# A change to a kernel

A Trainium2 kernel in Tile. Each change is traced through the code before it is run; then its result is given, and at the end why.

## The inputs

From the reference program:

~~~python
D_MODEL = 1024
BATCH = 1
SEQ = 1024
DEPTH = 1
DEC_BATCH = 8
DEC_SEQ = 8
PAST_LEN = 8192
PAGE_SIZE = 128
GLA_HEADS = 4
GLA_DK = 64
GLA_DV = 128
GLA_GATE_RANK = 16
GLA_GATE_NORM = 16.0
GLA_CHUNK = 32
MLA_HEADS = 8
MLA_Q_LORA = 256
MLA_KV_LORA = 128
MLA_NOPE = 64
MLA_ROPE = 32
MLA_V = 64
MLA_SCALE = (MLA_NOPE + MLA_ROPE) ** -0.5
ROPE_THETA = 10000.0
Q_BLOCK = 128
D_FF = 2816
CONV_W = 3
PLE_DIM = 256
EPS = 1e-6
NEG = -1e30
IN_SIZES = (GLA_HEADS * GLA_DK, GLA_HEADS * GLA_DK, GLA_HEADS * GLA_DV, GLA_HEADS * GLA_DV,
            GLA_GATE_RANK, MLA_Q_LORA, MLA_KV_LORA, MLA_ROPE)
IN_COLS = sum(IN_SIZES)
MIX_OUT = GLA_HEADS * GLA_DV + MLA_HEADS * MLA_V
kernel_name = "hymba_gla_mla_convffn_ple_step"
~~~

The reference program's inputs, by name, type and shape:

~~~text
x_prompt: float32 [1, 1024, 1024]
x_sample: float32 [8, 8, 1024]
cache_ckv: float32 [1, 640, 128, 128]
cache_krope: float32 [1, 640, 128, 32]
state_gla: float32 [1, 8, 4, 64, 128]
state_conv: float32 [1, 8, 2, 2816]
page_table: int32 [8, 64]
p_prompt: float32 [1, 1, 1024, 256]
p_sample: float32 [1, 8, 8, 256]
g_mix: float32 [1, 1024]
w_in: float32 [1, 1024, 1968]
gla_w_a2: float32 [1, 16, 256]
gla_b_a: float32 [1, 256]
gla_g_out: float32 [1, 128]
mla_g_qa: float32 [1, 256]
mla_w_qup: float32 [1, 256, 768]
mla_g_qn: float32 [1, 64]
mla_g_qr: float32 [1, 32]
mla_g_kva: float32 [1, 128]
mla_g_kr: float32 [1, 32]
mla_w_kvup: float32 [1, 128, 1024]
mla_g_kn: float32 [1, 64]
w_o: float32 [1, 1024, 1024]
g_ffn: float32 [1, 1024]
ffn_w_gate: float32 [1, 1024, 2816]
ffn_w_up: float32 [1, 1024, 2816]
ffn_conv_w: float32 [1, 3, 2816]
ffn_conv_b: float32 [1, 2816]
ffn_w_down: float32 [1, 2816, 1024]
g_ple: float32 [1, 1024]
ple_w_gate: float32 [1, 1024, 1024]
ple_w_proj: float32 [1, 256, 1024]
~~~

## The kernel

This version passes the check below. Parts that the changes do not touch are left out, as marked.

~~~python
from contextlib import ExitStack, nullcontext
import concourse.bass as bass
import concourse.tile as tile
from concourse import bass_isa, mybir
from concourse.masks import make_identity
from concourse._compat import with_exitstack
F32 = mybir.dt.float32
F32R = mybir.dt.float32r
BF16 = mybir.dt.bfloat16
I32 = mybir.dt.int32
AF = mybir.ActivationFunctionType
ALU = mybir.AluOpType
AX = mybir.AxisListType
PSUM = bass.MemoryType.PSUM
DRAM = bass.MemoryType.DRAM
P = 128
D = 1024
T = 1024
NT = 8
# ... lines 20 to 29 left out
NWB = 10
# ... lines 31 to 39 left out
def step_kernel(ctx: ExitStack, tc: tile.TileContext, A):
# ... lines 41 to 79 left out
    doT = dram.tile([D, T], F32, name="doT")
# ... lines 81 to 96 left out
    def split(hi, lo, src, lo_eng=None):
        cast = act.copy(hi, src)
        res = (lo_eng or dve).tensor_tensor(lo, src, hi.bitcast(F32), ALU.subtract)
        return cast.ins, res.ins
    def norm_rows(wk, x, rows, gb, out=None):
        junk = wk.tile([P, D], BF16, tag="sqd", name="junk", bufs=1)
# ... lines 103 to 108 left out
    def transpose_split(ps, xs, rows, put, here=False):
        for c0 in (0, 4):
            pt = ps([P, 4, P], "pt")
            for c in range(4):
                m = pe.transpose(pt[:, c, :rows], xs[:rows, (c0 + c) * P:(c0 + c + 1) * P], ident[:rows, :rows])
                if here and c0 == c == 0:
# ... lines 115 to 117 left out
    def mm3(ps, ah, al, bh, bl, first=True, last=True):
        pe.matmul(ps, ah, bh, start=first, stop=False)
        pe.matmul(ps, ah, bl, start=False, stop=False)
        return pe.matmul(ps, al, bh, start=False, stop=last)
    def wload(wp, src, kc, n, tag, bufs=None, sbufs=2, st=None, lo_eng=None, out=None):
# ... lines 123 to 137 left out
    def fold_rows(wk, ps, n, out, tag, bufs=None):
# ... lines 139 to 157 left out
    cp = ph1.enter_context(tc.tile_pool(name="cp", bufs=1, side="right"))
# ... lines 159 to 162 left out
    def pm(shape, name):
# ... lines 164 to 166 left out
    oL = ctile([P, H, R], F32, "oTm")
    z = {}
    mv = [[cst([P, 576], F32R, f"mv{i}{s}") for s in "hl"] for i in range(2)]
    qbd = [[cst([P, 4, 64], F32R, f"qbd{i}{s}") for s in "hl"] for i in range(2)]
# ... lines 171 to 196 left out
    wk = den.enter_context(tc.tile_pool(name="wk", bufs=2))
    wp = den.enter_context(tc.tile_pool(name="wp", bufs=3))
    xTs = xp.tile([P, 8, P], F32R, name="xTs")
    gmix = xp.tile([P, D], F32, name="gmix")
    w_in = A["w_in"][0]
    def wtile():
        return wp.tile([P, 2 * D], F32R, tag="w", name="w")
# ... lines 204 to 209 left out
    def load_kv():
        hl = [wk.tile([P, 1, D], F32R, tag="xin", name="wkv") for _ in range(2)]
        return [w[:, 0] for w in wload(wp, A["mla_w_kvup"][0], 1, D, "w", sbufs=3, out=hl)]
    def load_mix(c0, lo_eng=pool):
        w = wtile().rearrange("p (k s c) -> p k s c", k=8, s=2)
        hl = wload(wp, w_in[:, c0:c0 + P], 8, P, "w", sbufs=3, lo_eng=lo_eng, out=(w[:, :, 0], w[:, :, 1]))
        return hl + (w,)
    def load_lat(first, lo_eng=pool):
# ... lines 218 to 220 left out
        for k in range(8):
# ... lines 222 to 227 left out
            (lo_eng if k % 2 else dve).tensor_tensor(lo[k], r, h_, ALU.subtract)
# ... lines 229 to 232 left out
        pe.matmul(ps, x, w, start=first, stop=last)
    def proj_sample(w, bank, out=None):
        n = P
        ps = bank([P, 512], "ps_sm")
# ... lines 237 to 246 left out
    def latents(u, rows, tab, cq_out, ckv_out, kr_out):
        junk = wk.tile([P, D], BF16, tag="sqd", name="junk", bufs=1)
# ... lines 249 to 282 left out
    def sample_x():
        x = wk.tile([P, D], F32, tag="xin", name="xin_s")
# ... lines 285 to 287 left out
        transpose_split(pm, x, R, lambda c0: (xTs[:, c0:c0 + 4, 0:R], xTs[:, c0:c0 + 4, R:2 * R]))
    def sample_u(u, w):
        ps = pm([P, 512], "ps_sm")
# ... lines 291 to 294 left out
        pt = pm([P, 512], "pt_us")
# ... lines 296 to 299 left out
    def sample_latents(u):
# ... lines 301 to 304 left out
        pt = pm([P, 4, P], "pt_cqs")
# ... lines 306 to 310 left out
    def sample_weights():
        hl = [cp.tile([P, 8, P], F32R, tag="craw", name="wqe", bufs=3).rearrange("p a c -> p (a c)")[:, 0:768]
# ... lines 313 to 315 left out
        for f in range(2):
            hi = [hl[2 * f][:, k] for k in range(2)]
            lo = [l1[k] if f else hl[1][:, k] for k in range(2)]
# ... lines 319 to 324 left out
    def sample_q(cqT, wq):
        qsum = []
        qs2 = wk.tile([P, D], F32, tag="xin", name="qsum")
        for f in range(2):
            ps = pm([P, 512], "ps_qs")
# ... lines 330 to 336 left out
    def absorb_weights():
        wkr = wk.tile([P, D], F32, tag="xin", name="wkr")
# ... lines 339 to 344 left out
        for c0 in (0, 4):
            pt = pm([P, 4, P], "pt_wk")
# ... lines 347 to 350 left out
    def sample_absorb(q, WkT):
        qT = cp.tile([P, H, R], F32, tag="sn", name="qT_s", bufs=3)[0:64]
        pt = pm([P, H, R], "pt_q")
# ... lines 354 to 356 left out
        ps = pm([P, H, R], "ps_qp")
        for h in range(H):
            pe.matmul(ps[:, h, :], WkT[:, h, :], qT[:, h, :], start=True, stop=True)
        act.activation(qp, ps, AF.Copy, scale=-4.0)
        q4 = wk.tile([P, H, 4, 32], F32, tag="xin", name="q4")[:R]
        dve.tensor_copy(q4, q[:R, :, 64:96].unsqueeze(2).broadcast_to([R, H, 4, 32]))
        pt = pm([P, H, R], "pt_qr")
# ... lines 364 to 370 left out
    def page_indices():
# ... lines 372 to 384 left out
        ps = pm([P, 512], "ps_idx")
# ... lines 386 to 408 left out
    def seq_setup(b):
# ... lines 410 to 414 left out
        for f in range(2):
            pool.tensor_copy(m4[0][:, f], qpv[:, f])
            pool.tensor_tensor(m4[1][:, f], qpv[:, f], m4[0][:, f].bitcast(F32), ALU.subtract)
        for j in range(4):
# ... lines 419 to 422 left out
            pool.tensor_tensor(qb4[1], qv, qb4[0].bitcast(F32), ALU.subtract)
    def rope_scores(o, g0):
# ... lines 425 to 427 left out
        rp = pm([P, 512], "crp")
# ... lines 429 to 435 left out
        sp_ = pm([P, 512], "csr")
# ... lines 437 to 442 left out
    def turn(o, g0):
# ... lines 444 to 446 left out
        tp = (pd if alone else pm)([P, 4, P], "ctp")
# ... lines 448 to 450 left out
        if ahead[0] % 3 == 2:
            cTh, cTl = (z["ct"].tile([P, 4, P], F32R, tag="cT" + k, name="cT" + k, bufs=1) for k in "hl")
        else:
            cTh, cTl = (cp.tile([P, 4, P], F32R, tag="cT" + k, name="cT" + k, bufs=2) for k in "hl")
        split(cTh[:, :gn], cTl[:, :gn], tp[:, :gn])
        turned_c.append((cTh, cTl))
    def pre(blk, o, g0):
# ... lines 458 to 462 left out
        for n, g in groups[len(turned_c):k + 1 + ("fill" in z)]:
            turn(blk[n], g)
# ... lines 465 to 492 left out
    def behind():
        return tc.issue_after(z["chain"]) if "fill" in z and "chain" in z else nullcontext()
# ... lines 495 to 498 left out
    def stage_b(o):
# ... lines 500 to 518 left out
        for c0, c1, src in ((0, 8, o.craw), (8, nt, newc)):
            if c0 < c1:
                act.copy(ch[:, c0:c1, 0:128], src)
                pool.tensor_tensor(ch[:, c0:c1, 128:256], src, ch[:, c0:c1, 0:128].bitcast(F32), ALU.subtract)
    def stage_c1(o):
        nt = o.nt
        sb = o.sn[:, :nt, :]
        mt = pm([P, 512], "mt")
# ... lines 527 to 541 left out
        dve.tensor_tensor(sb, sb, mt[:, P:P + 64].unsqueeze(1).broadcast_to([P, nt, 64]), ALU.subtract)
# ... lines 543 to 545 left out
        pool.tensor_tensor(phl[:, :nt, 64:128], sb, phl[:, :nt, 0:64].bitcast(F32), ALU.subtract)
# ... lines 547 to 552 left out
    def stage_pv(o):
# ... lines 554 to 557 left out
        o.pv = pv = pm([P, 512], "cpv")
        for i in range(nt):
            pe.matmul(pv[:, 0:258], phl[:, i, :], o.ch[:, i, :], start=i == 0, stop=i == nt - 1)
        if (o.b, o.bi) == (NB - 1, 7):
            acc = z["late"][:, 0:258]
# ... lines 563 to 569 left out
    def stage_c2(o):
# ... lines 571 to 574 left out
        if b == NB - 1:
            lo, rl, ol = (z["late"][0:64, c0:c1] for c0, c1 in ((258, 516), (516, 517), (520, 648)))
# ... lines 577 to 587 left out
        pt = pm([P, 512], "pt_ol")
        pe.transpose(pt[:, 0:64], ol, ident[:64, :64])
        act.copy(oL[:, :, b * 8:b * 8 + 8], pt[:, 0:64].rearrange("p (h t) -> p h t", t=8))
    def cache_stream():
        todo = [(b, bi) for b in range(NB) for bi in range(8)]
        N = len(todo)
        blk = {}
        for n in range(2):
            blk[n] = stage_load(*todo[n], n)
        pre(blk, blk[0], 0)
        yield
        for n in range(N + 2):
            z["block"] = n
            if n + 2 < N:
                blk[n + 2] = stage_load(*todo[n + 2], n + 2)
            if n < N:
                pre(blk, blk[n], 4)
                main(blk[n], 0)
            if 0 <= n - 2:
                stage_pv(blk[n - 2])
            if 0 <= n - 1 < N:
                stage_b(blk[n - 1])
            yield
            if n < N:
                if blk[n].nt == 9:
                    pre(blk, blk[n], 8)
                    main(blk[n], 4)
                    pre(blk, blk[n + 1], 0)
                    main(blk[n], 8)
                else:
                    if n + 1 < N:
                        pre(blk, blk[n + 1], 0)
                    main(blk[n], 4)
            if 0 <= n - 1 < N:
                stage_c1(blk[n - 1])
            if 0 <= n - 2:
                stage_c2(blk.pop(n - 2))
            yield
        WvT = z["WvT"].rearrange("p (h c) -> p h c", h=8)
        po = pm([P, H, R], "po_mla")
# ... lines 628 to 630 left out
        z["oTm"] = oTm = ctile([P, 4, P], F32R, "oTm")
        for e in range(2):
            rr = slice(64 * e, 64 * e + 64)
            act.copy(oTm[rr, :, 0:R], pov[:, :, e, :])
            dve.tensor_tensor(oTm[rr, :, R:2 * R], pov[:, :, e, :], oTm[rr, :, 0:R].bitcast(F32), ALU.subtract)
    def prompt_half(hf):
# ... lines 637 to 639 left out
        hs = slice(hf * 512, hf * 512 + 512)
# ... lines 641 to 657 left out
        def load_x():
# ... lines 659 to 661 left out
            else:
                x = wk.tile([P, D], F32, tag="xin", name="xin")
            sp.dma_start(x, A["x_prompt"][0, t * P:(t + 1) * P, :])
            loaded.append(x)
        def next_x(i):
            xs_ = z.setdefault("xs", [])
            room = []
            if i == 2:
                xw = wp.tile([P, 2, D], F32, tag="w", name="xw")
                room = [xw[:, 0], xw[:, 1]]
            elif i == 0:
                room = [wk.tile([P, D], F32, tag="xin", name="xin") for _ in range(2)]
# ... lines 674 to 713 left out
        else:
            xl = [wk.tile([P, D], F32R, tag="xin", name="wlt") for _ in range(2)]
# ... lines 716 to 719 left out
        def gates(G, G0):
# ... lines 721 to 724 left out
            put_gates(G, hs)
# ... lines 726 to 729 left out
        def post(c, st, w, G=None):
            c0 = c * P
            if c < 4:
                sp.dma_start(dgqk[c0:c0 + P, hs], st)
            if hf == 0:
# ... lines 735 to 738 left out
                if c == 11:
                    put_gates(G, hs)
# ... lines 741 to 746 left out
        def rank():
# ... lines 748 to 752 left out
            sp.dma_start(dga[1:17, hs], ga[:16])
            sp.dma_start(dga[0, hs].rearrange("(a b) -> a b", a=4), ones64[0:4])
# ... lines 755 to 884 left out
    def log_gate(g, gaT, rows, wa2):
        ps = pd([P, 512], "ps_z")
# ... lines 887 to 892 left out
        dve.scalar_tensor_tensor(z[:rows], ps[:rows, 0:256], 0.0, e[:rows], ALU.min, ALU.subtract)
# ... lines 894 to 905 left out
        pt = pd([P, 4, P], "pt_go")
# ... lines 907 to 919 left out
    def gla_sample(g, wa2, gout, mq, mk):
# ... lines 921 to 928 left out
        ps = pd([P, 512], "ps_bs")
# ... lines 930 to 943 left out
        dve.tensor_tensor(kev, bl.broadcast_to([P, 16, 8]), b.rearrange("p a (b t) -> p (a b) t", t=8), ALU.subtract)
# ... lines 945 to 960 left out
        at = g.tile([R, 4, R], F32, tag="ats", name="ats", bufs=1)
# ... lines 962 to 978 left out
        pt = pd([P, 512], "pt_ke")
# ... lines 980 to 1002 left out
        at = [g.tile([P, 4, P], F32, tag=f"at{i}", name=f"at{i}", bufs=1) for i in range(2)]
# ... lines 1004 to 1088 left out
    def prompt_attention(ap):
        def load(h):
            ld = {}
            for nm, src, w in (("q", dq, 96), ("k", dk, 96), ("v", dv, 64)):
                t_ = ap.tile([P, NT, w], F32, tag="ld" + nm, name="ld" + nm, bufs=1)
                sp.dma_start(t_, src[:, h * w:(h + 1) * w].rearrange("(t p) c -> p t c", p=P))
                ld[nm] = t_
# ... lines 1096 to 1150 left out
        def values(h, g):
# ... lines 1152 to 1156 left out
            for j in range(nj + 1):
                if j < nj:
# ... lines 1159 to 1172 left out
                    pool.tensor_tensor(pl[:, c0:], p[:, c0:], ph[:, c0:].bitcast(F32), ALU.subtract)
# ... lines 1174 to 1193 left out
                yield w
                w2 = next(y, None)
                if w2 is not None:
                    yield w2
            yield from y
        def prepare(n):
            h, g = divmod(n, 2)
            if g == 0:
                yield from operands(h, ld.pop(h))
                if h + 1 < H:
                    ld[h + 1] = load(h + 1)
            mx = yield from shifts(h, g)
            rows(h, g, mx)
        yield from prepare(0)
        for n in range(2 * H):
            yield from both(values(*divmod(n, 2)), prepare(n + 1) if n + 1 < 2 * H else iter(()))
    cs = cache_stream()
    done = object()
    def dense():
        for hf in range(2):
            z["part"] = 2 * hf
            if hf:
                z["gla"] = gla_weights()
            yield from prompt_half(hf)
        den.close()
        wa2 = const.tile([17, 256], F32, tag="gtile", name="wa2")
        sp.dma_start(wa2[0:1], A["gla_b_a"])
        sp.dma_start(wa2[1:17], A["gla_w_a2"][0])
        with ExitStack() as s2:
            g, g2 = (s2.enter_context(tc.tile_pool(name=nm, bufs=2, reuse_waits="tile")) for nm in ("g", "g2"))
            z["part"] = 4
            sample = gla_sample(g, wa2, *z["gla"])
            for n, w in enumerate(gla_prompt(g2, wa2, *z["gla"])):
                yield w
                if n > GS0:
                    z["part"] = 5
                    w2 = next(sample, None)
                    if w2 is not None:
                        yield w2
            for w in sample:
                yield w
        with ExitStack() as s2:
            ap = s2.enter_context(tc.tile_pool(name="ap", bufs=2, reuse_waits="tile"))
            z["part"] = 6
            yield from prompt_attention(ap)
        z["part"] = 7
        wo_room()
    chunks, wos, wow = {}, {}, {}
    def stage(shape, dt, name):
        return z["sg"].tile(shape, dt, tag="stage", name=name, bufs=3)
    def stg(shape, dt):
        return stage(shape, dt, "stg")
    def fold_tile(shape, dt, name):
        return z["sg"].tile(shape, dt, tag="fd", name=name, bufs=1)
    def wo_rows(c, n):
        hl = [z["wf"].tile([P, 512], F32R, tag=f"s{n}{k}", name=f"s{k}", bufs=2) for k in "hl"]
        raw = stage([P, 512], F32, "oraw")
        sp.dma_start(raw, doT[c * P:(c + 1) * P, n * 512:n * 512 + 512])
        split(*hl, raw)
        wos[c, n] = hl
    def wo_cols(c, f):
        hl = [z["wq"].tile([P, 512], F32R, tag=f"wd{f}{k}", name=f"wd{k}", bufs=2) for k in "hl"]
        raw = stage([P, 512], F32, "wraw")
        sp.dma_start(raw, A["w_o"][0][c * P:(c + 1) * P, f * 512:f * 512 + 512])
        split(*hl, raw)
        wow[c, f] = hl
    def hrows(t):
        return z["hs"] if t == NT else z["h"][t] if isinstance(z["h"], dict) else z["h"][:, t, :]
    def wo_unit(grp, t, f):
        n, tt, cs = t // 4, slice(t % 4 * P, t % 4 * P + P), slice(f * 512, f * 512 + 512)
        ps = pd([P, 512], "ps_dn")
        last = NB * 8 - 1 < z["block"]
        with nullcontext() if last else behind():
            for i, c in enumerate(grp):
                (sh, sl), (wh, wl) = wos[c, n], wow[c, f]
                m = pe.matmul(ps, sh[:, tt], wh, start=i == 0, stop=False)
                if i == 0 and last:
                    tc.keep_in_program_order(m)
                pe.matmul(ps, sh[:, tt], wl, start=False, stop=False)
                m = pe.matmul(ps, sl[:, tt], wh, start=False, stop=i == len(grp) - 1)
# ... lines 1274 to 1291 stand in the diff
        rows = P if t < NT else R
        x = hrows(t)
        s0, s1 = (z["ss"][:rows, 2 * t + f:2 * t + f + 1] for f in range(2))
        for f, s_ in enumerate((s0, s1)):
            junk = z["junk"].tile([P, 512], BF16, tag="junk", name="junk")
            act.activation(junk[:rows], x[:, f * 512:f * 512 + 512], AF.Square, scale=1.0 / 32.0, accum_out=s_)
        pool.tensor_scalar(s0, s0, s1, EPS, ALU.add, ALU.add)
        pool.tensor_tensor(z["rs"][:rows, t:t + 1], s0, mhalf[:rows, 0:1], ALU.pow)
    def xnorm(t, xn, eng):
        rows = P if t < NT else R
        x = hrows(t)
        r = z["rs"][:rows, t:t + 1]
        if eng is dve:
            dve.scalar_tensor_tensor(xn[:rows], x, r, z["gb"][:rows], ALU.mult, ALU.mult)
        else:
            act.activation(xn[:rows], x, AF.Copy, scale=r)
            pool.tensor_tensor(xn[:rows], xn[:rows], z["gb"][:rows], ALU.mult)
    def conv_state():
        cvec = stage([88, P], F32, "cvec")
        sp.dma_start(cvec[0:66], A["ffn_conv_w"][0].rearrange("j (f p) -> (j f) p", p=P))
        sp.dma_start(cvec[66:88], A["ffn_conv_b"][0].rearrange("(f p) -> f p", p=P))
        pt = pd([P, 512], "pt_cv")
        pe.transpose(pt[:, 0:88], cvec, ident[:88, :88])
        convT = z["convT"] = z["fx"].tile([P, 88], F32, name="convT")
        act.copy(convT, pt[:, 0:88])
        prev = z["fx"].tile([P, 352], F32, name="prev")
        scv = A["state_conv"][0].rearrange("b j (f p) -> (b j f) p", p=P)
        for c0 in range(0, 352, P):
            n = min(P, 352 - c0)
            sc = stage([P, P], F32, "sc")
            sp.dma_start(sc[:n], scv[c0:c0 + n])
            pt = pd([P, 512], "pt_sc")
            pe.transpose(pt[:, 0:n], sc[:n], ident[:n, :n])
            act.copy(prev[:, c0:c0 + n], pt[:, 0:n])
        z["prv"] = prev.rearrange("p (b j f) -> p f b j", b=8, j=2)
        z["cout"] = z["fx"].tile([P, 18, NF], F32, name="cout")
    def residual(hp, by_tile=False):
        if by_tile:
            z["h"] = {t: hp.tile([P, D], F32, name=f"h{t}") for t in order[:2]}
            z["hs"] = z["fx"].tile([R, D], F32, name="hs")
        else:
            z["h"] = hp.tile([P, NT, D], F32, name="h")
        z["gb"] = hp.tile([P, D], F32, name="gb")
        z["ss"] = hp.tile([P, 2 * NT + 2], F32, name="ss")
        z["rs"] = hp.tile([P, NT + 1], F32, name="rs")
        z["junk"] = hp
        hp.tile([P, 512], BF16, tag="junk", name="junk")
        if by_tile:
            z["h"].update({t: hp.tile([P, D], F32, name=f"h{t}") for t in order[2:]})
    def opened(nm, bufs=1, **kw):
        s = ctx.enter_context(ExitStack())
        z[nm] = s.enter_context(tc.tile_pool(name=nm, bufs=bufs, reuse_waits="tile", **kw))
        return s
    def gain(nm):
        sp.dma_start(z["gb"], A[nm][0].partition_broadcast(P))
    room = {}
    order = (6, 7, 0, 3, 1, 4, 2, 5)
    def wo_room():
        opened("fx")
        room["hp"] = opened("hp")
        residual(z["hp"], True)
        room["wq"] = opened("wq", 2)
        room["fb"] = opened("fb")
        z["late"], z["WvT"] = (z["fb"].tile([P, n], F32, name=nm) for nm, n in (("late", 648), ("WvT", 512)))
        room["wf"] = opened("wf", 2)
        room["ct"] = opened("ct")
        room["sg"] = opened("sg")
    def wo_units():
        for g in range(3):
            grp = (2 * g, 2 * g + 1)
            f0 = g % 2
            quarters = ((0, f0), (0, 1 - f0), (1, 1 - f0), (1, f0))
            for q, (n, f) in enumerate(quarters):
                if g == 0 and q == 0:
                    for ld, x in ((wo_rows, 0), (wo_cols, 0)):
                        for c in grp:
                            ld(c, x)
                    for t in range(NT):
                        sp.dma_start(hrows(t), A["x_prompt"][0, t * P:(t + 1) * P, :])
                        if t == 3:
                            for ld, x in ((wo_cols, 1), (wo_rows, 1)):
                                for c in grp:
                                    ld(c, x)
                    sp.dma_start(z["hs"], A["x_sample"].rearrange("b t d -> (b t) d"))
                    yield
                for t in range(4 * n, 4 * n + 4):
                    wo_unit(grp, t, f)
                    if q == 2 and t == 4 and g < 2:
                        for e in range(2):
                            down_sample([(oTg[:, c], wow[c, e]) for c in grp], pd, e)
                    yield
                nx = (grp[0] + 2, grp[1] + 2)
                for c in nx:
                    if q == 1:
                        wo_rows(c, 0)
                    elif q == 2:
                        wo_cols(c, 1 - f0)
                    elif q == 3:
                        wo_cols(c, f0)
                        wo_rows(c, 1)
            if g == 0:
                conv_state()
                gain("g_ffn")
                sp.dma_start(z["WvT"].rearrange("p (h c) -> p h c", h=8),
                             A["mla_w_kvup"][0].rearrange("p (h c) -> p h c", c=P)[:, :, 64:128])
        for t in order:
            for f in range(2):
                wo_unit((6, 7), t, f)
                if f:
                    normed(t)
                yield
    dhp, dhs = dram.tile([T, D], F32, name="dhp"), dram.tile([R, D], F32, name="dhs")
    dh = [dhp[t * P:(t + 1) * P, :] for t in range(NT)] + [dhs]
    ds = [dram.tile([P, T], F32, name=f"ds{f}") for f in range(NF)]
    def normed(t):
        row_scale(t)
        x = hrows(t)
        act.dma_start(dh[t], x)
        xnorm(t, x, pool if VIAP >> t & 1 else dve)
    def fill(n):
        for _ in range(n):
            z["units"] += next(z["fill"], done) is None
    dn = dense()
    live_c, live_d, ncache, due, tdense = True, True, 0, 0.0, 0.0
    while next(dn) >= 0:
        pass
    while live_c or live_d:
        if live_c and (not live_d or due <= tdense):
            due += 4.4 * PACE[z["part"]]
            live_c = next(cs, done) is not done
            ncache += 1
        else:
            w = next(dn, done)
            live_d = w is not done
            tdense += w if live_d else 0.0
            if not live_d:
                z["fill"], z["units"], z["slot"] = wo_units(), 0, 0
                fill(1)
                print("cache steps at the end of dense", ncache)
    convT, prv, cout = (z[k] for k in ("convT", "prv", "cout"))
    ph1.close()
    psT = ctx.enter_context(tc.tile_pool(name="psT", bufs=2, space=PSUM, reuse_waits="tile"))
    def p2t(shape, name):
        return psT.tile(shape, F32, tag="t", name=name)
    def p2(shape, name):
        return psT.tile(shape, F32, tag="b", name=name, bufs=1)
    turn = [3]
    def both(shape, name):
        turn[0] = (turn[0] + 1) % 6
        return (pd, pm, pd, pm, pd, p2)[turn[0]](shape, name)
    tw = opened("tw")
    w45 = [wload(z["tw"], A["w_o"][0][c * P:(c + 1) * P, :], 1, D, "w45", 2, 3, stg) for c in (4, 5)]
    NP = 384
    NR = T - 2 * NP + R
    rx = opened("xhl", side="right")
    xb = {nm: [z["xhl"].tile([P, 4, NP], F32R, name=f"x{nm}{s}") for s in "hl"] for nm in ("t2", "t1", "22", "21", "11")}
    xr = [z["xhl"].tile([P, 8, NR], F32R, name=f"xr{s}") for s in "hl"]
    def turned_rest(t):
        rows = P if t < NT else R
        pc = slice((t - 6) * P, (t - 6) * P + rows)
        transpose_split(p2t, hrows(t), rows, lambda c0: tuple(x[:, c0:c0 + 4, pc] for x in xr), t == NT)
    def quarter(t, f):
        return hrows(t)[:, f * 512:f * 512 + 512].rearrange("p (k n) -> p k n", n=P)
    def put(t, nm, src, eng):
        return split(*(x[:, :, t * P:(t + 1) * P] for x in xb[nm]), src, eng)
    def turned_pair(t):
        pt = {}
        for nm, bank, rows, k0 in (("11", p2t, t, 0), ("12", pd, t + 3, 0), ("22", pd, t + 3, 4), ("21", p2t, t, 4)):
            pt[nm] = bank([P, 4, P], "pt")
            for k in range(4):
# ... lines 1462 to 1468 stand in the diff
        z["x21"] = put(t, "21", pt["21"], dve)[1]
        pool.tensor_tensor(t3, t2, b11, ALU.subtract)
        dve.tensor_tensor(b11, pt["21"], t2, ALU.subtract)
        put(t, "t2", t2, pool)
        put(t, "t1", t1, dve)
    def last_sums(t):
        put(t, "t3", quarter(t + 3, 1), pool)
        put(t, "t4", quarter(t, 0), dve)
    wgu = {}
    def wstage():
        return z["fw"].tile([P, 4, P], F32, tag="st", name="st", bufs=6)
    ring = [0]
    def wroom():
        i = ring[0] % NWB
        ring[0] += 1
        where, n = (z["fw"], 4) if i < 4 else (z["fv"], NWB - 4)
        return [where.tile([P, 4, P], F32R, tag="w" + s, name="w" + s, bufs=n) for s in "hl"]
    def block(src, lo_eng, hl=None):
        hl = hl or wroom()
        z["blk"] = split(*hl, src, lo_eng)
        return hl
    def ff_weights(f):
        for _ in weight_parts(f):
            pass
    def weight_parts(f):
        fs = slice(f * P, (f + 1) * P)
        raw, hl = [], wroom()
        for nm in ("ffn_w_gate", "ffn_w_up"):
            for i in range(2):
                r = wstage()
                sp.dma_start(r, A[nm][0][i * 512:(i + 1) * 512, fs].rearrange("(k p) c -> p k c", p=P))
                raw.append(r)
        g0, g1, u0, u1 = raw
        s1, s2 = wstage(), wstage()
        w = wgu[f] = {}
        w["g0"] = block(g0, dve, hl)
        w["g1"] = block(g1, dve)
        yield
        pool.tensor_tensor(s1, u0, u1, ALU.add)
        pool.tensor_tensor(s2, s1, g0, ALU.subtract)
# ... lines 1509 to 1520 stand in the diff
            for k in range(4):
                mm3(ps[:, :NR], w[nm][0][:, k], w[nm][1][:, k], xr[0][:, 4 * i + k], xr[1][:, 4 * i + k],
                    i == k == 0, i == 1 and k == 3)
        return ps
    def tmp(nm):
        return z["tp"].tile([P, NP], F32, tag=nm, name=nm, bufs=2 if nm == "v" else 1)
    acc_s = []
    late = []
    wds = {}
    def sample_weights(f, half):
        raw = z["tp"].tile([P, 512], F32, tag="wr", name="wr", bufs=1)
        sp.dma_start(raw, A["ffn_w_down"][0][f * P:(f + 1) * P, half * 512:half * 512 + 512])
        wds[f, half] = [z["tp"].tile([P, 512], F32R, tag="wd" + s, name="wd" + s, bufs=2) for s in "hl"]
        split(*wds[f, half], raw, dve)
    def sample_rows(f, half):
        if f == 0:
            acc_s.append(p2t([P, 512], "ps_ds"))
        for i, w_ in enumerate(wds.pop((f, half))):
            pe.matmul(acc_s[half], chunks[f], w_, start=f == 0 and i == 0, stop=f == NF - 1 and i == 1)
    def ff_chunk(f):
        tp = z["tp"]
        w = wgu.pop(f)
        a = tp.tile([P, 2 + T + 80], F32, tag=f"a{f % 2}", name="a", bufs=1)
        a_s = a[:, 2 + T:].rearrange("p (b t) -> p b t", t=10)
        cv = tp.tile([P, NTOK], F32, tag=f"cv{f % 2}", name="cv", bufs=1)
        cvs = cv[:, T:].rearrange("p (b t) -> p b t", t=8)
        w3 = [convT[:, j * NF + f:j * NF + f + 1] for j in range(4)]
        def conv(n0, n1):
            dve.tensor_scalar(cv[:, n0:n1], a[:, n0:n1], w3[0], w3[3], ALU.mult, ALU.add)
            for j in (1, 2):
                dve.scalar_tensor_tensor(cv[:, n0:n1], a[:, n0 + j:n1 + j], w3[j], cv[:, n0:n1], ALU.mult, ALU.add)
        def product(wn, xn):
            ps = both([P, 512], "ps_gu")[:, :NP]
            for k in range(4):
                mm3(ps, w[wn][0][:, k], w[wn][1][:, k], xb[xn][0][:, k], xb[xn][1][:, k], k == 0, k == 3)
            return ps
        pool.memset(a[:, 0:2], 0.0)
        pool.tensor_copy(a_s[:, :, 0:2], prv[:, f])
        m1, m2 = product("g0", "11"), product("g1", "21")
        v, q, m5c = tmp("v"), tmp("q"), tmp("m5")
        act.copy(v, m1)
        dve.tensor_tensor(a[:, 2:2 + NP], m2, v, ALU.add)
        def gate_rest():
            pg = rest(w, ("g0", "g1"), both)
            act.copy(a[:, 2 + 2 * NP:2 + T], pg[:, :T - 2 * NP])
            act.copy(a_s[:, :, 2:10], pg[:, T - 2 * NP:NR].rearrange("p (b t) -> p b t", t=8))
        if f:
            gate_rest()
        if f + 1 < NF:
            ff_weights(f + 1)
        conv(0, NP)
        act.activation(cv[:, 0:NP], cv[:, 0:NP], AF.Silu)
        m6 = product("s2", "t2")
        dve.tensor_tensor(v, m6, v, ALU.add)
        if late:
            sample_rows(late[0], 0)
        sample_weights(f, 0)
        m5 = product("s1", "t1")
        act.copy(m5c, m5)
        dve.tensor_tensor(q, m5, v, ALU.add)
        if f == NF - 1:
            sample_rows(late.pop(0), 1)
            sample_weights(f, 1)
        m3 = product("s4", "22")
        dve.tensor_tensor(a[:, 2 + NP:2 + 2 * NP], m3, q, ALU.add)
        ss_ = tp.tile([P, P], F32R, tag="ssm", name="ssm", bufs=2)
        last = f == NF - 1
        def up_rest():
            return rest(w, ("u0", "u1"), both)
        def convolved():
            conv(NP, T)
            dve.tensor_scalar(cvs, a_s[:, :, 0:8], w3[0], w3[3], ALU.mult, ALU.add)
            for j in (1, 2):
                dve.scalar_tensor_tensor(cvs, a_s[:, :, j:j + 8], w3[j], cvs, ALU.mult, ALU.add)
            pool.tensor_copy(cout[:, 0:2, f], a[:, T:T + 2])
            pool.tensor_copy(cout[:, 2:18, f].rearrange("p (b j) -> p b j", j=2), a_s[:, :, 8:10])
            act.activation(cv[:, NP:], cv[:, NP:], AF.Silu)
        def gated_rest(pu):
            dve.tensor_tensor(cv[:, 2 * NP:], cv[:, 2 * NP:], pu[:, :NR], ALU.mult)
            if last:
                dve.tensor_copy(ss_[:, 0:R], cv[:, T:])
            else:
                act.copy(ss_[:, 0:R], cv[:, T:])
            dve.tensor_tensor(ss_[:, R:2 * R], cv[:, T:], ss_[:, 0:R].bitcast(F32), ALU.subtract)
        if last:
            pu = up_rest()
            convolved()
            gated_rest(pu)
        m7 = product("s3", "t3")
        dve.tensor_tensor(v, m7, v, ALU.add)
        pool.tensor_tensor(m5c, m5c, v, ALU.add)
        if late:
            sample_rows(late.pop(0), 1)
        if not last:
            sample_weights(f, 1)
        m4 = product("u1", "t4")
        dve.tensor_tensor(v, m4, v, ALU.add)
        if not f:
            turned_rest(NT)
            gate_rest()
        if not last:
            pu = up_rest()
        pool.tensor_tensor(cv[:, 0:NP], cv[:, 0:NP], v, ALU.mult)
        if not last:
            convolved()
        pool.tensor_tensor(cv[:, NP:2 * NP], cv[:, NP:2 * NP], m5c, ALU.mult)
        if not last:
            gated_rest(pu)
        (pool if last else sp).dma_start(ds[f], cv[:, 0:T])
        chunks[f] = ss_
        late.append(f)
    for _ in z["fill"]:
        pass
    turned_rest(6)
    turned_rest(7)
    for t in range(3):
# ... lines 1637 to 1643 stand in the diff
    rx2 = opened("xh2", side="right")
    xb.update({nm: [z["xh2"].tile([P, 4, NP], F32R, name=f"x{nm}{s}") for s in "hl"] for nm in ("t4", "t3")})
    fw = opened("fw", side="right")
# ... lines 1647 to 1652 stand in the diff
        for t in range(3):
            last_sums(t)
# ... lines 1655 to 1662 stand in the diff
    for nm, n, k in (("a0", 2 + T + 80, 1), ("v", NP, 2), ("a1", 2 + T + 80, 1), ("ssm", P, 2), ("cv1", NTOK, 1), ("cv0", NTOK, 1)):
        z["tp"].tile([P, n], F32R if nm == "ssm" else F32, tag=nm, name=nm, bufs=k)
    for f in range(NF):
        ff_chunk(f)
    for half in range(2):
        sample_rows(late[0], half)
    rt.close()
    fv.close()
    fw.close()
    rx2.close()
    rx.close()
    NK = NF // 2
    opened("hp")
    residual(z["hp"])
    h, hs = z["h"], z["hs"]
    opened("fq", side="right")
    opened("fb", side="right")
    opened("xs", side="right")
    rw = opened("wf")
    z["sg"] = z["wf"]
    chunks.clear()
    xg = {}
    oring = [0]
    def raws():
        return z["xs"].tile([P, 2, 512], F32, tag="r", name="raw2", bufs=5)
    def xrooms(t):
        for e in range(2):
            n = t * 2 + e
            if n < NK:
                yield z["xs"].tile([P, 8, P], F32R, tag=place_of(n), name="xg", bufs=1)
            else:
                yield z["xs"].tile([P, 8, P], F32R, tag="r", name="xg", bufs=5)
    def turned(t):
        if t == NT:
            z["xss"] = xss = z["fb"].tile([P, 8, P], F32R, tag="xss", name="xss")
            transpose_split(p2t, hs, R, lambda c0: tuple(xss[:, c0:c0 + 4, s * R:(s + 1) * R] for s in range(2)))
            return
        xg[t] = tuple(xrooms(t))
        transpose_split(p2t, hrows(t), P, lambda c0: tuple(x[:, c0:c0 + 4] for x in xg[t]))
    def oroom():
        oring[0] = (oring[0] + 1) % 4
        return z["wf"].tile([P, 2, 2, 512], F32R, tag=f"o{oring[0]}", name="o", bufs=1)
    def rows_of(i, e, k):
        return ds[2 * k + e][:, i * 512:i * 512 + 512]
    def cols_of(e, j, k):
        return A["ffn_w_down"][0][(2 * k + e) * P:(2 * k + e + 1) * P, j * 512:j * 512 + 512]
    SEVEN = (1, 5, 6, 3, 7, 2, 4)
    SOURCES = {1: ((0, 0), (0, 0)), 5: ((1, 1), (0, 1)), 6: ((0, 0), (1, 1)), 7: ((1, 1), (0, 0)), 4: ((1, 1), (1, 0)),
               3: ((0, 1), (1, 1)), 2: ((0, 1), (1, 0))}
    st, src, ops, opd, acc = {}, {}, {}, [], {}
    def place_of(k):
        return f"st{(k + 3) % NK}"
    def load(p, k):
        if p == 1:
            st[k] = z["xs"].tile([P, 2, 512], F32, tag=place_of(k), name="st2", bufs=1)
        r = st[k] if p == 1 else raws()
        a, b = SOURCES[p]
        sp.dma_start(r[:, 0], rows_of(*a, k))
        sp.dma_start(r[:, 1], cols_of(*b, k))
        x = None
        if p == 5:
            x = stage([P, 512], F32, "raw")
            sp.dma_start(x, rows_of(1, 0, k))
        src[p, k] = r, x
    def operands(p, k):
        (r, x), s2 = src.pop((p, k)), st[k]
        with tc.issue_after(opd[-2][1]) if len(opd) > 1 else nullcontext():
            if p == 5:
                dve.tensor_tensor(s2[:, 1], r[:, 1], s2[:, 1], ALU.subtract)
                dve.tensor_tensor(s2[:, 0], r[:, 0], x, ALU.add)
            elif p == 6:
                dve.tensor_tensor(s2[:, 1], r[:, 1], s2[:, 1], ALU.subtract)
                dve.tensor_tensor(s2[:, 0], s2[:, 0], r[:, 0], ALU.subtract)
            elif p == 7:
                dve.tensor_tensor(r, r, s2, ALU.subtract)
            elif p == 4:
                dve.tensor_tensor(r[:, 1], r[:, 1], s2[:, 1], ALU.subtract)
            elif p == 3:
                dve.tensor_tensor(r[:, 0], r[:, 0], s2[:, 0], ALU.subtract)
        o = oroom()
        opd.append(split(o[:, 0], o[:, 1], s2 if p in (5, 6) else r))
        ops[p, k] = o
    def banks(n):
        kinds = (pm, pm, p2t, p2t) if n % 2 else (pd, pd, pd, p2)
# ... lines 1747 to 1755 left out
    def folded(p, t):
        ps = acc[p][t]
# ... lines 1758 to 1765 left out
        elif p == 7:
            dve.tensor_tensor(h21, h21, ps, ALU.subtract)
# ... lines 1768 to 1779 left out
        pt = p2t([P, 512], "pt_gk")
# ... lines 1781 to 1783 left out
    def ple_gate(c):
        hl = []
        for i in range(2):
            hi, lo = ((z["pl"] if c % 2 else z["fq"]).tile([P, 4, 256], F32R, tag="gu" + s, name="gu" + s, bufs=2) for s in "hl")
            for k0 in (0, 2):
# ... lines 1789 to 1791 left out
                for k in range(2):
                    gk = z["gk"][:, 4 * i + k0 + k:4 * i + k0 + k + 1]
                    act.activation(hi[:, k0 + k], raw[:, k], AF.Copy, scale=gk)
                    dve.scalar_tensor_tensor(lo[:, k0 + k], raw[:, k], gk, hi[:, k0 + k].bitcast(F32), ALU.mult, ALU.subtract)
            hl.append((hi, lo))
        return hl
    def ple_in(c):
        th, tl = (z["fq"].tile([P, T], F32R, tag="p" + s, name="p" + s, bufs=2) for s in "hl")
# ... lines 1800 to 1831 left out
    sp.dma_start(hs, dh[NT])
    pT, wpl = [], None
    for i, (p, k) in enumerate(steps):
# ... lines 1835 to 1853 left out
        if p == 1 and k == 1:
            with tc.issue_after(opd[-1][0]):
                for half in range(2):
                    fold_sample(acc_s[half], half)
# ... lines 1858 to 1910 left out
    def ple_sample(c, ws):
        cs = slice(c * 256, c * 256 + 256)
        wj, wg = ws
        ps = both([P, 2, 256], "ps_pg")
# ... lines 1915 to 1921 left out
        t_ = fold_tile([R, 2, 256], F32, "fd")
        act.copy(t_, ps[R:2 * R])
        dve.tensor_tensor(t_, t_, ps[0:R], ALU.add)
        act.activation(sg[:R, 0], t_[:, 0], AF.Sigmoid, scale=z["rs"][:R, NT:NT + 1])
        dve.tensor_tensor(sg[:R, 0], sg[:R, 0], t_[:, 1], ALU.mult)
        dve.tensor_tensor(sg[:R, 0], sg[:R, 0], hs[:, cs], ALU.add)
# ... lines 1928 to 1951 left out
_OUTS = [("y_p", (T, D)), ("y_s", (R, D)), ("ckv_p", (T, P)), ("krope_p", (T, 32)), ("gla_p", (1, 4, 64, P)),
         ("conv_p", (2, DFF)), ("ckv_s", (R, P)), ("krope_s", (R, 32)), ("gla_s", (8, 4, 64, P)),
         ("conv_s", (8, 2, DFF))]
_SHAPES = [(1, T, D), (8, 8, D), (1, 1, T, P), (1, 1, T, 32), (1, 1, 4, 64, P), (1, 1, 2, DFF), (1, 8, 8, P),
# ... lines 1956 to 1973 left out
def kernel(**inputs):
# ... lines 1975 to 1977 left out
    arrays.update(_rope_tables())
# ... lines 1979 to 1981 left out
~~~

## The check

Each version is built for the chip and then run in the instruction-level simulator with its race detector on. The run must end, and the outputs must be finite and agree with the reference within bounds. A version can fail by a data race, a semaphore race, a deadlock, NaN or inf, wrong values, a read of memory that it has not written, or a refusal by the build. The simulator fills memory that was never written with NaN and refuses most reads of bytes that still belong to an earlier tile. Tile gives a tile its slot at its first write; tiles of one tag take their slots in the order in which the code first writes them, while other ready work may be reordered; a deadlock over slots is found when the kernel is built.

## Change 1, to the kernel above

~~~diff
--- before.py
+++ after.py
@@ -1274,18 +1274,23 @@
         z["chain"] = m.ins
         h = hrows(t)[:, cs]
         dve.tensor_tensor(h, h, ps, ALU.add)
-    def down_sample(parts, bank, f, here=False):
+    def down_sample(parts, bank, f, here=False, late=False):
         ps = bank([P, 512], "ps_ds")
         for i, (ss_, (wh, wl)) in enumerate(parts):
             m = pe.matmul(ps, ss_, wh, start=i == 0, stop=False)
             if here and i == 0:
                 tc.keep_in_program_order(m)
             pe.matmul(ps, ss_, wl, start=False, stop=i == len(parts) - 1)
-        fold_sample(ps, f)
-    def fold_sample(ps, f):
+        fold_sample(ps, f, late)
+    def fold_sample(ps, f, late=False):
         hs = z["hs"][:, f * 512:(f + 1) * 512]
         t_ = fold_tile([R, 512], F32, "fd")
+        z["fold"] = hs, t_, ps
         act.copy(t_, ps[R:2 * R])
+        if not late:
+            fold_on()
+    def fold_on():
+        hs, t_, ps = z["fold"]
         dve.tensor_tensor(hs, hs, t_, ALU.add)
         dve.tensor_tensor(hs, hs, ps[0:R], ALU.add)
     def row_scale(t):
@@ -1462,7 +1467,8 @@
                 pe.transpose(pt[nm][:, k], hrows(rows)[:, (k0 + k) * P:(k0 + k + 1) * P], ident)
         b11, t1, t2, t3 = quarter(t, 0), quarter(t, 1), quarter(t + 3, 0), quarter(t + 3, 1)
         act.copy(b11, pt["11"])
-        dve.tensor_tensor(t1, pt["12"], b11, ALU.subtract)
+        t1 = pt["12"]
+        dve.tensor_tensor(t1, t1, b11, ALU.subtract)
         dve.tensor_tensor(t2, pt["22"], t1, ALU.subtract)
         put(t, "22", pt["22"], dve)
         z["x11"] = put(t, "11", b11, pool)[1]
@@ -1509,12 +1515,13 @@
         w["s2"] = block(s2, dve)
         w["s1"] = block(s1, dve)
         yield
+        spare = None if f else wroom()
         pool.tensor_tensor(g1, g1, s2, ALU.subtract)
         w["s4"] = block(g1, dve)
         pool.tensor_tensor(g0, g0, u0, ALU.subtract)
         w["s3"] = block(g0, dve)
         w["u1"] = block(u1, pool)
-        w["u0"] = block(u0, pool)
+        w["u0"] = block(u0, pool, spare)
     def rest(w, names, bank):
         ps = bank([P, 512], "ps_gu")
         for i, nm in enumerate(names):
@@ -1637,7 +1644,7 @@
         turned_pair(t)
     for f in range(2):
         down_sample([(z["oTm"][:, c], [w[:, 0, f * 512:f * 512 + 512] for w in w45[c]]) for c in (0, 1)] +
-                    [(z["oTm"][:, c - 4], wow[c, f]) for c in (6, 7)], pm, f, f == 0)
+                    [(z["oTm"][:, c - 4], wow[c, f]) for c in (6, 7)], pm, f, f == 0, f == 1)
     tw.close()
     for nm in ("sg", "ct", "wf", "fb", "wq"):
         room[nm].close()
@@ -1647,6 +1654,8 @@
     first = weight_parts(0)
     with tc.issue_after(z["x21"]):
         next(first)
+    with tc.issue_after(z["blk"][1]):
+        fold_on()
     with tc.issue_after(z["x11"]):
         next(first)
     with tc.issue_after(z["blk"][0]), tc.issue_after(z["blk"][1]):
@@ -1655,8 +1664,6 @@
         normed(NT)
     room["hp"].close()
     fv = opened("fv", side="right")
-    for k in "hl":
-        z["fv"].tile([P, 4, P], F32R, tag="w" + k, name="w" + k, bufs=NWB - 4)
     for _ in first:
         pass
     rt = opened("tp")
~~~

### Trace

1. Hunks in order.
 a. `down_sample` and `fold_sample` gain `late`. The two DVE adds move to `fold_on`, which takes `hs, t_, ps` from `z["fold"]`. This touches tag `fd` of pool `sg` (bufs=1), one PSUM bank and `hs`.
 b. In `turned_pair`, `t1` becomes the PSUM tile `pt["12"]` instead of `quarter(t, 1)` in SBUF, and is written in place.
 c. `weight_parts(0)` takes `spare` from the ring after its second yield and gives it to `u0`.
 d. The last `down_sample` call passes `late` as `f == 1`.
 e. `fold_on()` is placed under `issue_after(z["blk"][1])`, after the closing of five pools and the first `next(first)`.
 f. The placeholder tiles of `fv` are removed.

2. Names of hunk a. The parameter `late` shadows the outer list `late` only inside two functions that never use the list. `fold_sample(acc_s[half], half)` in the later loop has `late=False`, so it sets `z["fold"]` and calls `fold_on()` at once, as do the calls from `wo_units`. The two calls at the end run f=0 (late False, folded at once) and f=1 (late True). `z["fold"]` therefore holds f=1's triple when the deferred call runs, and nothing overwrites it in between. The operands of each add stay legal: `hs` and `t_` are in SBUF, then `hs` and `ps[0:R]` are one SBUF and one PSUM. The names are sound.

3. Does the deferred add still reach `hs` before its readers? `normed(NT)` comes after `fold_on()` in the code, and it reads `hrows(NT)`, which is `z["hs"]`. The tile is in pool `fx`, which none of these closes touches. Tile's tracking on `hs` makes the row scale wait for the adds. That dependence closes.

4. Lifetime of `t_`. It comes from `z["sg"].tile(shape, dt, tag="fd", ..., bufs=1)`. After the f=1 call the code runs `for nm in ("sg", "ct", "wf", "fb", "wq"): room[nm].close()`, and only later `dve.tensor_tensor(hs, hs, t_, ALU.add)`. So `t_` is read after its pool has closed and its space has been offered to `xh2` and `fw`. Can those pools reach its bytes? On the right, `xhl` holds 10 × 6 KiB + 2 × 10 KiB = 80 KiB, `xh2` 4 × 6 = 24 KiB and `fw` 6 × 2 + 8 × 2 = 28 KiB, 132 KiB in all. With about 208 KiB usable, `fw` would lie at about 76 to 104 KiB if nothing else sits to its right. On the left, `sg` follows `fx` (about 7.3), `hp` (about 37), `wq` 16, `fb` 4.6, `wf` 16 and `ct` 8, thus at about 89 KiB plus the earlier allocations. The size of those earlier ones is left out, so the overlap is likely but not proved.

5. If it overlaps, what orders the two? A tile's release depends on all accessors of that tile. If the late add counts, an `fw` write over `t_` waits for `fold_on`. Yet `fold_on` is issued after `z["blk"][1]`, at that point the DVE subtraction of `block(g1, dve)`, which writes an `fw` tile and depends on the `fw` staging loads. That would be a cycle. If the late add does not count, the add reads bytes that have passed to another tile. Whether the build rejects a read after a close is not shown. This is a serious fault, though its exact form is open.

6. Hunk b, shapes. `pt["12"]` is `[P, 4, P]` and `quarter` gives `[P, 4, 128]`, so they match. Does anyone later read the old SBUF home `quarter(t, 1)`? `last_sums` reads only `quarter(t + 3, 1)` and `quarter(t, 0)`. `put(t, "t1", t1, dve)` now reads PSUM from ACT and then DVE with one PSUM input, while `t3` and `put(t, "t2", ...)` use Pool on SBUF data only. Pool therefore never meets PSUM. The 4-byte write into `pt["12"]` is allowed.

7. Hunk b, operands, for t = 0, 1, 2. First, `dve.tensor_tensor(t1, t1, b11, ALU.subtract)`: in0 is PSUM and in1 is the SBUF quarter, which is legal. Next comes the unchanged line `dve.tensor_tensor(t2, pt["22"], t1, ALU.subtract)`. Here `pt["22"]` is a `pd` bank and `t1` is now also a `pd` bank, so both tensor inputs are PSUM. The Trainium skill (PSUM) allows a VectorE instruction at most one tensor input from PSUM; with two, trn2 reads the second as zeros and reports no error. None of the listed exceptions fits a `tensor_tensor`. The printed code elsewhere moves one of two PSUM values through ACT first: `act.copy(t_, ps[R:2 * R])`, `act.copy(v, m1)`.

8. Consequence, were the instruction let through as the chip does it. `t2` would be `pt["22"]` itself instead of `pt["22"] - (pt["12"] - b11)`. `t3`, `t4` (from `b11 = pt["21"] - t2`) and the operand `"t2"` inherit the error. In `ff_chunk`, `product("s2", "t2")`, `product("s3", "t3")` and `product("u1", "t4")` feed the convolution gate and the up product, so the outputs would be wrong at full magnitude. The instruction breaks a hardware operand rule, and it is traced before the closed-pool read of step 4.

9. PSUM slots. `pt["12"]` now lives until the last `put`. The printed `banks` list names `pd` three times, and each `turned_pair` takes two. The DVE work of trip t needs no transpose of trip t+1, so PE waiting for a bank is not a cycle. The f=1 `pm` bank also lives longer; its definition is left out, and no PE work is printed between there and `fold_on` that its adds need.

10. Hunks c and f. In `weight_parts(0)` the ring gives i=0 to 3 from `fw` for g0, g1, s2, s1. Then spare takes i=4, s4 takes 5, s3 takes 6, u1 takes 7, and u0 writes into spare. The eight ring draws per f are unchanged, so f=1 still begins at i=8. Slots go by first write, and the order is s4, s3, u1, u0 as before, four of the six `fv` slots. The third part runs in `for _ in first`, after `fv` opens, so `spare` is taken from a pool that exists. For f from 1 onward `spare` is None and `block` calls `wroom()`. The removed placeholder was never written. Nothing breaks here.

11. Weighing. Two faults stand. The two-PSUM-input subtraction is certain on every schedule, is met first in tracing, and breaks an operand rule. The read of `t_` after `sg` closes may be a cycle or a stale read, depending on addresses and on a builder rule that is not shown. The forecast is that the version fails at the illegal DVE operand pair with a refusal by the build; should the build accept it, wrong values or a slot deadlock around `fold_on` are the next likeliest outcomes.

Verdict before the run: the build refuses it (chance of passing: 5 in 100).

### Result

The version was refused by the build.

~~~text
AssertionError: tensor_tensor: in0 and in1 cannot both be in PSUM; an instruction reads at most one non-scalar input from PSUM (copy one to SBUF first)
  line 1986, in kernel: nc = build(arrays)
  line 1979, in build: step_kernel(tc, A)
  line 1644, in step_kernel: turned_pair(t)
  line 1472, in turned_pair: dve.tensor_tensor(t2, pt["22"], t1, ALU.subtract)
~~~

## Trying a fix

Step 7 found this fault. In `turned_pair(t)`, the message's in0 is `pt["22"]` and its in1 is `t1`, which the new line `t1 = pt["12"]` puts in PSUM. A repair must bring one of them through SBUF. Staging `pt["22"]` in `t2` keeps `t1` in its bank.

~~~diff
--- before.py
+++ after.py
@@ -1470,5 +1470,6 @@
         t1 = pt["12"]
         dve.tensor_tensor(t1, t1, b11, ALU.subtract)
-        dve.tensor_tensor(t2, pt["22"], t1, ALU.subtract)
+        act.copy(t2, pt["22"])
+        dve.tensor_tensor(t2, t2, t1, ALU.subtract)
         put(t, "22", pt["22"], dve)
         z["x11"] = put(t, "11", b11, pool)[1]
~~~

The subtraction now has `t2` in SBUF and `t1` in PSUM, the same values as before. `t2` covers the half of row tile `t + 3` that the transposes into `pt["12"]` read, and they precede the copy, so tracking orders it. No space is added. The remaining risk is `fold_on()`, which reads `t_` after `sg` closes: if `fw` tiles lie on its bytes, a slot deadlock or a refused read may now show. That risk is substantial but unproved. Chance of passing: 62 in 100.

The patched version deadlocked.

~~~text
DeadlockException: Deadlock detected!
  line 1987, in kernel: nc = build(arrays)
  line 1979, in build: with tile.TileContext(nc, schedule_with_timeline_sim=True) as tc:
~~~

### A second try, on top of the first

The operand fault is gone, and a deadlock that it hid now shows. The message names no tile. Counted from the code, step 5's first reading is the likely cycle. `t_` lies in `sg`, which closes before `fold_on()` reads it, so `fw` tiles placed on its bytes must wait for those adds. The adds stand under `issue_after(z["blk"][1])`, and that instruction is the `lo` subtraction of `g1`, which writes and reads `fw` tiles. Neither side can come first. The overlap rests on left-out allocations. One repair is to give the late `t_` bytes that no pool takes before the adds. `quarter(0, 1)`, 2 KiB a partition, became free when `t1` moved to PSUM, and `hp` closes only after `fold_on()`. This keeps the deferral and its place in the DVE order.

~~~diff
--- before.py
+++ after.py
@@ -1285,5 +1285,5 @@
     def fold_sample(ps, f, late=False):
         hs = z["hs"][:, f * 512:(f + 1) * 512]
-        t_ = fold_tile([R, 512], F32, "fd")
+        t_ = hrows(0)[:R, 512:D] if late else fold_tile([R, 512], F32, "fd")
         z["fold"] = hs, t_, ps
         act.copy(t_, ps[R:2 * R])
~~~

`hrows(0)[:R, 512:D]` is last read by the transposes into `pt["21"]` of `turned_pair(0)`, which precede the copy in the code; `last_sums` never reads that half. `fw` was opened while `hp` was open, so its tiles cannot lie there, and `fv` or `tp` tiles may simply wait for the adds. No space is added. The risk is that the deadlock came from another hunk, such as the `spare` order, since the message names no tile. Chance of passing: 66 in 100.

The patched version passed the check.

The passing run confirms both repairs together: `t2` staged through SBUF, and the late `t_` moved to `hrows(0)[:R, 512:D]`. They cure the faults and keep both deferral and in-place `t1`, at the price of an ACT copy per trip. That `fw` tiles lay on the old bytes was a guess at left-out lines. Hunk c was not tested alone; the patched version was not run on a chip.

## Why change 1 failed

Two rules decide the case. A VectorE instruction may take at most one tensor input from PSUM, as the Trainium skill (PSUM) states and the builder asserts. Before the change, `t1` was `quarter(t, 1)`, an SBUF view, so the unchanged second subtraction stayed legal.

The second rule concerns storage. A tile placed on bytes of an earlier one waits for that tile's last use, even when that use is written after the pool's close. If the late use is itself ordered behind an instruction that needs the new tile, the build finds a deadlock. Before the change, `fold_sample` did both adds at once, ahead of the closes, so no use of `t_` stood behind any `fw` write. The second try changed only the home of the late `t_` and the deadlock went away, which bears out that this storage was in the cycle; which tile lay on it is not shown.

On a chip. The build refuses this version, so no program exists and nothing reaches a chip.

The trace in hindsight. The forecast was right. Step 7 decided the first result, by following `t1` into the unchanged subtraction and naming both operands as `pd` tiles.

Step 4 puts `fb` at "4.6"; `late` and `WvT` take (648 + 512) × 4 = 4640 bytes, 4.53 KiB. The sum of about 89 KiB stands.

Step 5 left two outcomes open for the late `fold_on`. The run of the first try ended in a deadlock, and the patched version, with only the late `t_` rehomed, passed. That supports its first reading, in which the late add counts as a use of the tile. Step 4's overlap itself still rests on left-out allocations. Step 9 leaves the definition of `pm` unseen, but its conclusion agrees with the pass, as does step 10's that hunks c and f break nothing.

To carry over. When a name is rebound from an SBUF tile to a PSUM tile, check every later instruction that reads that name, unchanged lines included, for a second PSUM tensor input on VectorE. When a use is deferred past its pool's close, check that nothing it is ordered behind needs the freed bytes.
